# A change to a kernel

A Trainium2 kernel in Tile for eight cores. Each change is traced through the code before it is run; then its result is given, and at the end why.

## The inputs

From the reference program:

~~~python
D_MODEL = 1024
BATCH = 1
SEQ = 512
DEPTH = 1
D_RNN = D_MODEL
RNN_BLOCKS = 16
RNN_BLOCK_W = D_RNN // RNN_BLOCKS
CONV_W = 4
LRU_C = 8.0
HEAD_DIM = 64
N_Q_HEADS = D_MODEL // HEAD_DIM
N_KV_HEADS = 4
GQA_GROUP = N_Q_HEADS // N_KV_HEADS
WINDOW = 128
ATTN_BLOCK = WINDOW
ROPE_THETA = 10000.0
Q_W = N_Q_HEADS * HEAD_DIM
KV_W = N_KV_HEADS * HEAD_DIM
D_FF = 4 * D_MODEL
PLE_DIM = 256
NORM_EPS = 1e-6
IN_WIDTHS = [D_RNN, D_RNN, Q_W, KV_W, KV_W, D_MODEL, D_MODEL]
IN_TOTAL = int(sum(IN_WIDTHS))
SPLIT_IDX = [int(v) for v in np.cumsum(IN_WIDTHS)[:-1]]
kernel_name = 'hybrid_rglru_swa_sink_gated_block'
_drawn_inputs = setup_float32
def setup_float32(seed: int = 0) -> dict:
    key = jax.random.key(0)
    ks = jax.random.split(key, 24)
    f32 = jnp.float32
    L = DEPTH
    def nrm(k, shape, scale):
        return jax.random.normal(k, shape, f32) * scale
    u = jax.random.uniform(ks[10], (L, D_RNN), f32, minval=0.9, maxval=0.999)
    s_a = u ** (1.0 / LRU_C)
    lru_lambda = jnp.log(s_a) - jnp.log1p(-s_a)
    return {
        'x': nrm(ks[0], (BATCH, SEQ, D_MODEL), 1.0),
        'p': nrm(ks[1], (DEPTH, BATCH, SEQ, PLE_DIM), 1.0),
        'g_mix': 1.0 + nrm(ks[2], (L, D_MODEL), 0.02),
        'w_in': nrm(ks[3], (L, D_MODEL, IN_TOTAL), D_MODEL ** -0.5),
        'conv_w': nrm(ks[4], (L, CONV_W, D_RNN), CONV_W ** -0.5),
        'conv_b': nrm(ks[5], (L, D_RNN), 0.01),
        'w_rg': nrm(ks[6], (L, RNN_BLOCKS, RNN_BLOCK_W, RNN_BLOCK_W), RNN_BLOCK_W ** -0.5),
        'b_rg': nrm(ks[7], (L, D_RNN), 0.01),
        'w_ig': nrm(ks[8], (L, RNN_BLOCKS, RNN_BLOCK_W, RNN_BLOCK_W), RNN_BLOCK_W ** -0.5),
        'b_ig': nrm(ks[9], (L, D_RNN), 0.01),
        'lru_lambda': lru_lambda,
        'w_rnn_proj': nrm(ks[11], (L, D_RNN, D_MODEL), D_RNN ** -0.5),
        'q_gain': 1.0 + nrm(ks[12], (L, HEAD_DIM), 0.02),
        'k_gain': 1.0 + nrm(ks[13], (L, HEAD_DIM), 0.02),
        'sinks': nrm(ks[14], (L, N_Q_HEADS), 0.5),
        'w_attn_proj': nrm(ks[15], (L, Q_W, D_MODEL), Q_W ** -0.5),
        'w_out': nrm(ks[16], (L, D_MODEL, D_MODEL), D_MODEL ** -0.5),
        'g_mlp': 1.0 + nrm(ks[17], (L, D_MODEL), 0.02),
        'w_up': nrm(ks[18], (L, D_MODEL, D_FF), D_MODEL ** -0.5),
        'w_down': nrm(ks[19], (L, D_FF, D_MODEL), D_FF ** -0.5),
        'g_ple': 1.0 + nrm(ks[20], (L, D_MODEL), 0.02),
        'w_ple_gate': nrm(ks[21], (L, D_MODEL, D_MODEL), D_MODEL ** -0.5),
        'w_ple_proj': nrm(ks[22], (L, PLE_DIM, D_MODEL), PLE_DIM ** -0.5),
    }
def setup_float32(seed=0):
    import zlib
    import numpy as np
    out = dict(_drawn_inputs(seed))
    spreads = {}
    factors = {'g_mix': 7.687,
     'conv_b': 9.256,
     'b_rg': 57.987,
     'b_ig': 51.896,
     'q_gain': 8.0,
     'k_gain': 8.0,
     'sinks': 64.0,
     'g_mlp': 17.072,
     'g_ple': 200.0,
     'w_ple_gate': 29.144,
     'p': 8.0,
     'w_ple_proj': 8.0}
    for name, (base, spread) in spreads.items():
        noise = np.random.default_rng([zlib.crc32(name.encode()), seed]).standard_normal(out[name].shape)
        drawn = base * np.exp(spread * noise) if base else spread * noise
        out[name] = __import__('jax').numpy.asarray(drawn.astype(out[name].dtype))
    for name, factor in factors.items():
        out[name] = (out[name] * factor).astype(out[name].dtype)
    return out
def setup_inputs():
    return {k: jnp.asarray(v).astype(jnp.bfloat16) for k, v in setup_float32(0).items()}
~~~

## The kernel

This version passes the check below.

~~~python
import numpy as np
import concourse.bass as bass
import concourse.tile as tile
from concourse import mybir
from concourse.masks import make_identity
AF = mybir.ActivationFunctionType
ALU = mybir.AluOpType
AX = mybir.AxisListType
BF = mybir.dt.bfloat16
F32 = mybir.dt.float32
ALL = ("core_a", "core_b", "hbm")
GROUPS = [list(range(8))]
EPS = 1e-6
NEG = -1e30
def input_shard_spec():
    return {
        "x": (None, ALL, None),
        "conv_w": (None, None, ALL),
        "conv_b": (None, ALL),
        "w_rg": (None, ALL, None, None),
        "b_rg": (None, ALL),
        "w_ig": (None, ALL, None, None),
        "b_ig": (None, ALL),
        "lru_lambda": (None, ALL),
        "w_rnn_proj": (None, None, ALL),
        "sinks": (None, ALL),
        "w_attn_proj": (None, None, ALL),
        "w_out": (None, None, ALL),
        "g_mlp": (None, ALL),
        "w_up": (None, None, ALL),
        "w_down": (None, ALL, None),
        "g_ple": (None, ALL),
        "w_ple_gate": (None, None, ALL),
        "w_ple_proj": (None, None, ALL),
    }
def _tables():
    inv = 10000.0 ** (-np.arange(0, 64, 2, dtype=np.float32) / np.float32(64))
    ang = np.arange(512, dtype=np.float32)[:, None] * inv[None, :].astype(np.float32)
    c, s = np.cos(ang).astype(np.float32), np.sin(ang).astype(np.float32)
    both = np.stack([c.reshape(4, 128, 32), s.reshape(4, 128, 32)], 0)
    return np.ascontiguousarray(both.transpose(2, 0, 1, 3).reshape(128, 256))
def kernel(tc, ins, outs):
    nc = tc.nc
    out = outs[0]
    V, S, G, T = nc.vector, nc.scalar, nc.gpsimd, nc.tensor
    ET = mybir.EngineType
    table = nc.inline_tensor(_tables())
    with (
        tc.tile_pool(name="w", bufs=1) as wp,
        tc.tile_pool(name="ex", bufs=1) as xp,
        tc.tile_pool(name="sb", bufs=1) as sp,
        tc.tile_pool(name="tmp", bufs=2) as tp,
        tc.tile_pool(name="ps", bufs=1, space=bass.MemoryType.PSUM) as pp,
    ):
        ring = [1]
        def bank(name, b, shape=(128, 512), dt=F32):
            return pp.tile(list(shape), dt, name=name, tag=f"b{b}", bufs=1)
        def mm(name, shape=(128, 512), dt=F32):
            ring[0] += 1
            return bank(name, ring[0] % 6, shape, dt)
        def tps(name, shape=(128, 1024)):
            return pp.tile(list(shape), BF, name=name, tag="tp", bufs=2)
        def sb(name, shape, dt=F32):
            return sp.tile(list(shape), dt, name=name)
        xh = [xp.tile([128, 4, 8, 64], BF, name=f"xh{c}") for c in range(2)]
        xo = xp.tile([64, 8, 128], BF, name="xo")
        CH = ((0, 128), (128, 256), (256, 512))
        u_all, m_all, h_all = ([xp.tile([128, 8, hi - lo], BF, name=f"{n}_all{c}") for c, (lo, hi) in enumerate(CH)]
                               for n in "umh")
        o_all = [xp.tile([128, 8, 256], BF, name=f"o_all{c}") for c in range(2)]
        s1_all = [xp.tile([128, 8, 2], F32, name=f"s1_all{c}") for c in range(2)]
        d_all = [xp.tile([128, 8, 128], BF, name=f"d_all{t}") for t in range(4)]
        x2_all = [xp.tile([128, 8, 128], BF, name=f"x2_all{t}") for t in range(4)]
        s2_all = [xp.tile([128, 8, 1], F32, name=f"s2_all{t}") for t in range(4)]
        y_all = [xp.tile([128, 8, 128], BF, name=f"y_all{t}") for t in range(4)]
        shared = xh + [xo] + u_all + o_all + m_all + h_all + s1_all + d_all + x2_all + s2_all + y_all
        xs = sb("xs", (128, 512), BF)
        gmb = sb("gmb", (128, 512), BF)
        nc.sync.dma_start(out=xs[:], in_=ins["x"][0].rearrange("t (h c) -> h t c", h=2))
        nc.sync.dma_start(out=gmb[:], in_=ins["g_mix"][0].rearrange("(h c) -> h c", h=2).unsqueeze(1).broadcast_to([2, 64, 512]))
        pid = nc.scalar.partition_id()
        w_in = ins["w_in"][0]
        def cols(dst, start, n, eng):
            eng.dma_start(out=dst, in_=w_in[:, bass.ds(start, n)].rearrange("(k p) f -> p k f", p=128))
        wx, wg, wga, wgb = (wp.tile([128, 8, 128], BF, name=n) for n in ("wx", "wg", "wga", "wgb"))
        wqkv = wp.tile([128, 8, 256], BF, name="wqkv")
        cols(wx[:], pid * 128, 128, nc.scalar)
        cols(wqkv[:, :, 0:128], pid * 128 + 2048, 128, nc.scalar)
        wkv = w_in[:, 3072:3584].rearrange("(k p) (a f) -> p k a f", p=128, a=2)
        gain = sb("gain", (128, 2, 64), BF)
        nc.sync.dma_start(out=gain[:, 0, :], in_=ins["q_gain"][0:1, :].broadcast_to([128, 64]))
        nc.sync.dma_start(out=gain[:, 1, :], in_=ins["k_gain"][0:1, :].broadcast_to([128, 64]))
        tab = sb("tab", (128, 2, 4, 32))
        nc.sync.dma_start(out=tab[:].rearrange("p a t d -> p (a t d)"), in_=table[:, :])
        vec = sb("vec", (8, 128), BF)
        vec2 = sb("vec2", (2, 128), BF)
        wgs = sb("wgs", (128, 2, 64), BF)
        sink_b = sb("sink_b", (128, 2), BF)
        xt = sb("xt", (64, 8, 128), BF)
        idb = sb("idb", (128, 128), BF)
        onec = sb("onec", (128, 1))
        pm = sb("pm", (128, 2, 64))
        mhalf = sb("mhalf", (128, 6))
        zero = sb("zero", (128, 128), BF)
        v_sb = sb("v_sb", (128, 4, 65), BF)
        V.memset(zero[:], 0.0)
        epsc = sb("epsc", (128, 1))
        V.memset(epsc[:], EPS)
        V.memset(mhalf[:], -0.5)
        V.memset(onec[:], 1.0)
        oneb = sb("oneb", (128, 1), BF)
        V.memset(oneb[:], 1.0)
        one8 = sb("one8", (128, 8))
        V.memset(one8[:], 1.0)
        V.memset(v_sb[:, :, 64:65], 1.0)
        with tc.collective(
            replica_groups=GROUPS, sems=len(shared), shared_outs=[a[:] for a in shared]
        ) as cc, tc.manual_schedule(engines={ET.PE, ET.Activation, ET.DVE, ET.Pool, ET.SP}):
            sem = dict(zip([a.name for a in shared], cc.sems))
            def exchange(dst, src, **pattern):
                inc = cc.remote_dma_broadcast_einops(dst[:], src, remote_sem=sem[dst.name], **pattern)
                cc.wait_inc(sem[dst.name], inc, acquire=[dst[:]])
            def gather(dst, src):
                exchange(dst, src, repeat="R p f -> S p R f")
            def a2a(dst, src):
                exchange(dst, src, rearrange="R p S f -> S p R f")
            make_identity(nc, idb[:])
            for i, n in enumerate(("conv_b", "b_rg", "b_ig", "lru_lambda")):
                G.dma_start(out=vec[i:i + 1, :], in_=ins[n][0:1, :])
            G.dma_start(out=vec[4:8, :], in_=ins["conv_w"][0])
            G.dma_start(out=wgs[:, 0, :], in_=ins["w_rg"][0].rearrange("b i j -> (b i) j"))
            G.dma_start(out=wgs[:, 1, :], in_=ins["w_ig"][0].rearrange("b i j -> (b i) j"))
            G.dma_start(out=sink_b[:], in_=ins["sinks"][0:1, :].broadcast_to([128, 2]))
            dum = sb("dum", (128, 1))
            S.activation(dum[:], onec[:], AF.Sqrt)
            wps = bank("warm", 5)
            def spin(n):
                w = wps
                for i in range(n):
                    T.matmul(w[:, 0:128], zero[:], zero[:], start=True, stop=True)
            ssx = sb("ssx", (128, 1))
            jx = tp.tile([128, 512], BF, name="jx", bufs=1)
            V.tensor_tensor_reduce(out=jx[:], in0=xs[:], in1=xs[:], scale=1.0, scalar=0.0,
                                   op0=ALU.mult, op1=ALU.add, accum_out=ssx[:])
            for h in range(2):
                hs = slice(64 * h, 64 * h + 64)
                V.tensor_copy(pm[hs, :, :], idb[hs, hs].unsqueeze(1).broadcast_to([64, 2, 64]))
            sxp = bank("sxp", 0, (128, 1))
            spin(12)
            T.matmul(sxp[:], pm[:].rearrange("p a b -> p (a b)"), ssx[:], start=True, stop=True)
            rx = sb("rx", (128, 1))
            S.activation(rx[:], sxp[:], AF.Sqrt, scale=1.0 / 1024, bias=epsc[:])
            V.reciprocal(rx[:], rx[:])
            spin(9)
            hx = sb("hx", (128, 512), BF)
            hxT = [sb(f"hxT{c}", (128, 4, 64), BF) for c in range(2)]
            for c in range(2):
                cs = slice(256 * c, 256 * c + 256)
                V.scalar_tensor_tensor(out=hx[:, cs], in0=xs[:, cs], scalar=rx[:], in1=gmb[:, cs],
                                       op0=ALU.mult, op1=ALU.mult)
            for c in range(2):
                hps = tps(f"hps{c}", (128, 256))
                for j in range(2):
                    T.transpose(hps[:, 128 * j:128 * j + 128], hx[:, 256 * c + 128 * j:256 * c + 128 * j + 128], idb[:])
                V.tensor_copy(hxT[c][:].rearrange("p a b -> p (a b)"), hps[:])
                exchange(xh[c], hxT[c][:], repeat="R p c t -> S p c R t")
            G.memset(wqkv[0:1, 0, 128:129], 0.0)
            pid2 = nc.sync.partition_id()
            for a in range(2):
                nc.sync.dma_start(out=wqkv[:, :, 128 + 64 * a:192 + 64 * a],
                                  in_=wkv[:, :, a, bass.ds((pid2 // 2) * 64, 64)])
            cols(wg[:], pid2 * 128 + 1024, 128, nc.sync)
            cols(wga[:], pid2 * 128 + 3584, 128, nc.sync)
            cols(wgb[:], pid2 * 128 + 4608, 128, nc.sync)
            nc.sync.dma_start(out=xt[:].rearrange("p s f -> p (s f)"), in_=ins["x"][0])
            for i, n in enumerate(("g_mlp", "g_ple")):
                nc.sync.dma_start(out=vec2[i:i + 1, :], in_=ins[n][0:1, :])
            p_sb = sb("p_sb", (128, 4, 256), BF)
            nc.sync.dma_start(out=p_sb[:], in_=ins["p"][0, 0].rearrange("(t p) f -> p t f", p=128))
            def load_w(name, key, n, k=8):
                w = wp.tile([128, k, n], BF, name=name)
                nc.sync.dma_start(out=w[:], in_=ins[key][0].rearrange("(k p) f -> p k f", p=128))
                return w
            wpp = load_w("wpp", "w_ple_proj", 128, 2)
            wrp = load_w("wrp", "w_rnn_proj", 128)
            wap = load_w("wap", "w_attn_proj", 128)
            wo = load_w("wo", "w_out", 128)
            wu = load_w("wu", "w_up", 512)
            wd = wp.tile([128, 4, 1024], BF, name="wd")
            wd_in = ins["w_down"][0].rearrange("(k p) f -> p k f", p=128)
            nc.sync.dma_start(out=wd[:, 0:1, :], in_=wd_in[:, 0:1, :])
            wpg = wp.tile([128, 8, 128], BF, name="wpg")
            spin(10)
            hT = {}
            for c in range(2):
                for j in range(2):
                    for h in range(2):
                        hT[4 * h + 2 * c + j] = xh[c][:, 2 * j + h].rearrange("p r t -> p (r t)")
            KO = [0, 4, 1, 5, 2, 6, 3, 7]
            vps = tps("vps", (128, 8))
            T.transpose(vps[:], vec[:], idb[0:8, 0:8])
            spin(10)
            cv = sb("cv", (128, 10))
            sp_ = sb("sp_", (128, 1))
            hb = sb("hb", (128, 2))
            c8 = sb("c8", (128, 1))
            gq = sb("gq", (128, 2, 64))
            V.tensor_scalar(out=gq[:, 0, :], in0=gain[:, 0, :], scalar1=0.125, scalar2=None, op0=ALU.mult)
            V.tensor_copy(gq[:, 1, :], gain[:, 1, :])
            gn = sb("gn", (128, 2, 32))
            V.tensor_scalar(out=gn[:], in0=gq[:, :, 32:64], scalar1=-1.0, scalar2=None, op0=ALU.mult)
            rc = sb("rc", (128, 4, 3, 64))
            rs = sb("rs", (128, 4, 3, 64))
            for h, g in ((0, 0), (1, 0), (2, 1)):
                bc = [128, 4, 32]
                V.tensor_mul(rc[:, :, h, 0:32], tab[:, 0], gq[:, g:g + 1, 0:32].broadcast_to(bc))
                V.tensor_mul(rc[:, :, h, 32:64], tab[:, 0], gq[:, g:g + 1, 32:64].broadcast_to(bc))
                V.tensor_mul(rs[:, :, h, 0:32], tab[:, 1], gn[:, g:g + 1, :].broadcast_to(bc))
                V.tensor_mul(rs[:, :, h, 32:64], tab[:, 1], gq[:, g:g + 1, 0:32].broadcast_to(bc))
                if h == 0:
                    V.tensor_copy(cv[:, 0:8], vps[:])
                    V.tensor_scalar(out=hb[:], in0=cv[:, 1:3], scalar1=0.5, scalar2=None, op0=ALU.mult)
                    S.activation(sp_[:], cv[:, 3:4], AF.Softplus, scale=-1.0)
                    S.activation(dum[:], sp_[:], AF.Tanh)
            V.tensor_scalar(out=c8[:], in0=sp_[:], scalar1=-8.0, scalar2=None, op0=ALU.mult)
            sink = sb("sink", (128, 2, 2))
            nsink = sb("nsink", (128, 2, 2))
            V.tensor_copy(sink[:], sink_b[:].unsqueeze(1).broadcast_to([128, 2, 2]))
            V.tensor_scalar(out=nsink[:], in0=sink[:], scalar1=-1.0, scalar2=None, op0=ALU.mult)
            wrg, wig = sb("wrg", (128, 128), BF), sb("wig", (128, 128), BF)
            for w, i in ((wrg, 0), (wig, 1)):
                G.memset(w[:], 0.0)
                for b in range(2):
                    G.tensor_copy(w[64 * b:64 * b + 64, 64 * b:64 * b + 64], wgs[64 * b:64 * b + 64, i, :])
            mask = sb("mask", (128, 2, 128))
            G.memset(mask[:], 0.0)
            G.affine_select(out=mask[:, 0, :], in_=mask[:, 0, :], compare_op=ALU.is_ge, fill=NEG, base=-1,
                            pattern=[[1, 128]], channel_multiplier=-1)
            G.affine_select(out=mask[:, 1, :], in_=mask[:, 1, :], compare_op=ALU.is_ge, fill=NEG, base=0,
                            pattern=[[-1, 128]], channel_multiplier=1)
            def z_part(ps, w, ks):
                for k in ks:
                    T.matmul(ps[:], w[:, k, :], hT[k], start=(k == KO[0]), stop=(k == KO[-1]))
            qps_ = [bank(f"qkv{i}", 1 + i, (128, 2, 256)) for i in range(2)]
            def qkv_mm(p, i, ks):
                t = 2 * p + i
                for k in ks:
                    T.matmul(qps_[p][:, i, :], hT[k][:, t * 128:(t + 1) * 128], wqkv[:, k, :],
                             start=(i == 0 and k == KO[0]), stop=(i == 1 and k == KO[-1]))
            zx = bank("zx", 0)
            z_part(zx, wx, KO[:4])
            z_part(zx, wx, KO[4:])
            for i in range(2):
                qkv_mm(0, i, KO)
            qkv_mm(1, 0, KO[:4])
            xc = sb("xc", (128, 512))
            S.activation(xc[:], zx[:], AF.Identity, scale=cv[:, 7:8], bias=cv[:, 0:1])
            xcb = sb("xcb", (128, 512), BF)
            for d in range(1, 4):
                dst = xc if d < 3 else xcb
                V.scalar_tensor_tensor(out=dst[:, d:512], in0=zx[:, 0:512 - d], scalar=cv[:, 7 - d:8 - d],
                                       in1=xc[:, d:512], op0=ALU.mult, op1=ALU.add)
                if d == 2:
                    G.tensor_copy(xcb[:, 0:3], xc[:, 0:3])
            qT = sb("qT", (128, 4, 128), BF)
            kT = sb("kT", (128, 4, 128), BF)
            rq_, ro_ = {}, {}
            def qk_square(p):
                ps = qps_[p]
                sq = tp.tile([128, 6, 64], F32, name="sq")
                S.activation(sq[:].rearrange("p (a b) d -> p a (b d)", a=2), ps[:, :, 0:192], AF.Square)
                return sq
            def v_copy(p):
                S.activation(v_sb[:, 2 * p:2 * p + 2, 0:64], qps_[p][:, :, 192:256], AF.Copy)
            def qk_sum(p, sq):
                ss = tp.tile([128, 6], F32, name="ss")
                V.tensor_reduce(out=ss[:], in_=sq[:], axis=AX.X, op=ALU.add)
                rq = tp.tile([128, 2, 3], F32, name="rq")
                rq_[p] = rq
                ss_[p] = ss
                if p == 0:
                    k_rstd(0)
            ss_ = {}
            def k_rstd(p):
                rq, ss = rq_[p], ss_[p]
                rf = rq[:].rearrange("p a b -> p (a b)")
                G.tensor_scalar(out=rf, in0=ss[:], scalar1=1.0 / 64, scalar2=EPS, op0=ALU.mult, op1=ALU.add)
                G.tensor_tensor(out=rq[:, :, 2], in0=rq[:, :, 2], in1=mhalf[:, 0:2], op=ALU.pow)
            def q_rstd(p):
                rq = rq_[p]
                G.tensor_tensor(out=rq[:, :, 0:2], in0=rq[:, :, 0:2],
                                in1=mhalf[:, 0:4].rearrange("p (a b) -> p a b", a=2), op=ALU.pow)
            def rope_t1(p):
                t1 = tp.tile([128, 2, 3, 64], F32, name="t1")
                t2 = tp.tile([128, 2, 3, 64], F32, name="t2")
                qr = tp.tile([128, 2, 3, 64], BF, name="qr")
                ro_[p] = (t1, t2, qr)
                V.tensor_mul(t1[:], qps_[p][:, :, 0:192].rearrange("p t (h d) -> p t h d", h=3),
                             rc[:, 2 * p:2 * p + 2])
            def rope_t2(p, halves=(0, 1)):
                t1, t2, qr = ro_[p]
                ps = qps_[p][:, :, 0:192].rearrange("p t (h d) -> p t h d", h=3)
                ts_ = slice(2 * p, 2 * p + 2)
                for a in halves:
                    lo, hi = 32 * a, 32 - 32 * a
                    V.tensor_mul(t2[:, :, :, lo:lo + 32], ps[:, :, :, hi:hi + 32], rs[:, ts_, :, lo:lo + 32])
            def q_add(p):
                t1, t2, qr = ro_[p]
                V.tensor_add(qr[:, :, 0:2, :], t1[:, :, 0:2, :], t2[:, :, 0:2, :])
            def k_scale(p):
                t1, t2, qr = ro_[p]
                G.tensor_add(t1[:, :, 2, :], t1[:, :, 2, :], t2[:, :, 2, :])
                G.tensor_mul(qr[:, :, 2, :], t1[:, :, 2, :], rq_[p][:, :, 2:3].broadcast_to([128, 2, 64]))
            def q_T(p):
                t1, t2, qr = ro_[p]
                qps = tps(f"qps{p}", (128, 2, 128))
                for i in range(2):
                    T.transpose(qps[:, i, :], qr[:, i, 0:2, :].rearrange("p h d -> p (h d)"), idb[:])
                kq_[p] = [(qT, qps)]
            def k_T(p):
                t1, t2, qr = ro_[p]
                kps = tps(f"kps{p}", (128, 2, 128))
                for i in range(2):
                    for h in range(2):
                        T.transpose(kps[64 * h:64 * h + 64, i, :], qr[:, i, 2, :], idb[:])
                kq_[p].append((kT, kps))
            kq_ = {}
            def kq_copy(p, which=(0, 1)):
                for w in which:
                    dst, src = kq_[p][w]
                    V.tensor_copy(dst[:, 2 * p:2 * p + 2, :], src[:])
            s_, pb_, es_ = {}, {}, {}
            def scores(c):
                ss_ = []
                for h in range(2):
                    hs = slice(64 * h, 64 * h + 64)
                    sps = bank(f"sps{c}{h}", h, (128, 2, 256))
                    for i in range(2):
                        n = 2 * c + i
                        if n == 0:
                            T.matmul(sps[:, 0, 128:256], qT[hs, 0, :], kT[hs, 0, :], start=True, stop=True)
                        else:
                            T.matmul(sps[:, i, :], qT[hs, n, :], kT[hs, n - 1:n + 1, :].rearrange("p a b -> p (a b)"),
                                     start=True, stop=True)
                    ss_.append(sps)
                s_[c] = ss_
            mx_ = {}
            def max_i(c, i):
                if i == 0:
                    mx_[c] = (tp.tile([128, 2, 2], F32, name="mx"), tp.tile([128, 2, 2, 256], F32, name="sv"))
                mx, sv = mx_[c]
                for h in range(2):
                    lo = 128 if 2 * c + i == 0 else 0
                    V.tensor_tensor_reduce(out=sv[:, i, h, lo:256], in0=s_[c][h][:, i, lo:256],
                                           in1=mask[:].rearrange("p a b -> p (a b)")[:, lo:256],
                                           scale=1.0, scalar=NEG, op0=ALU.add, op1=ALU.max,
                                           accum_out=mx[:, i, h:h + 1])
            def max_fin(c, fill=(None, None)):
                mx, sv = mx_[c]
                nm = tp.tile([128, 2, 2], F32, name="nm")
                V.scalar_tensor_tensor(out=nm[:], in0=mx[:], scalar=-1.0, in1=rq_[c][:, :, 0:2],
                                       op0=ALU.mult, op1=ALU.mult)
                if fill[0]:
                    fill[0]()
                V.tensor_tensor(out=nm[:], in0=nm[:], in1=nsink[:], op=ALU.min)
                if fill[1]:
                    fill[1]()
                ea = tp.tile([128, 2, 2], F32, name="ea")
                V.tensor_add(ea[:], nm[:], sink[:])
                s_[c] = (sv, nm, ea)
            def exps(c):
                sv, nm, ea = s_[c]
                pb = tp.tile([128, 2, 2, 256], BF, name="pb")
                for i in range(2):
                    for h in range(2):
                        lo = 128 if 2 * c + i == 0 else 0
                        S.activation(pb[:, i, h, lo:256], sv[:, i, h, lo:256], AF.Exp, bias=nm[:, i, h:h + 1],
                                     scale=rq_[c][:, i, h:h + 1])
                S.activation(ea[:], ea[:], AF.Exp)
                pb_[c] = pb
            o_sb = [sb(f"o_sb{c}", (128, 256), BF) for c in range(2)]
            pT_s = {}
            def p_T(c, parts=(0, 1)):
                pb = pb_[c]
                if 0 in parts:
                    pT_s[c] = tp.tile([128, 2, 2, 2, 128], BF, name="pT")
                pT = pT_s[c]
                for i in parts:
                    lo = 1 if 2 * c + i == 0 else 0
                    pps = tps(f"pps{c}{i}", (128, 2, 2, 128))
                    for h in range(2):
                        for a in range(lo, 2):
                            T.transpose(pps[:, h, a, :], pb[:, i, h, a * 128:(a + 1) * 128], idb[:])
                    if c == 0:
                        V.tensor_copy(pT[:, i, :, lo:2, :], pps[:, :, lo:2, :])
                    else:
                        S.activation(pT[:, i, :, lo:2, :], pps[:, :, lo:2, :], AF.Copy)
            ops_ = {}
            def pv_mm(c):
                pT = pT_s[c]
                ops = bank(f"ops{c}", 2 - 2 * c, (128, 2, 2, 65))
                for i in range(2):
                    n = 2 * c + i
                    for h in range(2):
                        for a in range(1 if n == 0 else 0, 2):
                            T.matmul(ops[:, i, h, :], pT[:, i, h, a, :], v_sb[:, n - 1 + a, :],
                                     start=(a == 1 if n == 0 else a == 0), stop=(a == 1))
                ops_[c] = ops
            def pv_out(c):
                ops = ops_[c]
                ea = s_[c][2]
                den = tp.tile([128, 2, 2], F32, name="den")
                V.tensor_add(den[:], ops[:, :, :, 64], ea[:])
                V.reciprocal(den[:], den[:])
                ot = tp.tile([128, 2, 2, 64], BF, name="ot")
                V.tensor_mul(ot[:], ops[:, :, :, 0:64], den[:].unsqueeze(3).broadcast_to([128, 2, 2, 64]))
                ot_[c] = ot
            ot_ = {}
            otp_ = {}
            def o_T_mm(c):
                ot = ot_[c]
                otp = tps(f"otp{c}", (128, 2, 128))
                for i in range(2):
                    T.transpose(otp[:, i, :], ot[:, i].rearrange("p h d -> p (h d)"), idb[:])
                otp_[c] = otp
            def o_T(c):
                V.tensor_copy(o_sb[c][:], otp_[c][:].rearrange("p a b -> p (a b)"))
            sq0 = qk_square(0)
            v_copy(0)
            gr, gi = bank("gr", 3), bank("gi", 4)
            T.matmul(gr[:], wrg[:], xcb[:], start=True, stop=True)
            T.matmul(gi[:], wig[:], xcb[:], start=True, stop=True)
            qkv_mm(1, 0, KO[4:])
            qkv_mm(1, 1, KO)
            qk_sum(0, sq0)
            thr, thi = sb("thr", (128, 512)), sb("thi", (128, 512))
            S.activation(thr[:], gr[:], AF.Tanh, bias=hb[:, 0:1], scale=0.5)
            S.activation(thi[:], gi[:], AF.Tanh, bias=hb[:, 1:2], scale=0.5)
            a2 = sb("a2", (128, 512))
            S.activation(a2[:], thr[:], AF.Exp, bias=c8[:], scale=c8[:])
            sq1_ = qk_square(1)
            hm = thr
            av = a2
            bt = thi
            zg = bank("zg", 5)
            rope_t1(0)
            rope_t2(0)
            q_add(0)
            k_scale(0)
            q_T(0)
            kq_copy(0, (0,))
            V.tensor_scalar(out=hm[:], in0=a2[:], scalar1=1.0, scalar2=-1e-30, op0=ALU.subtract, op1=ALU.min)
            k_T(0)
            kq_copy(0, (1,))
            q_rstd(0)
            qk_sum(1, sq1_)
            k_rstd(1)
            z_part(zg, wg, KO[:2])
            scores(0)
            z_part(zg, wg, KO[2:])
            S.activation(av[:], a2[:], AF.Sqrt)
            S.activation(hm[:], hm[:], AF.Sqrt, scale=-0.25)
            rope_t1(1)
            max_i(0, 0)
            max_i(0, 1)
            max_fin(0, (lambda: rope_t2(1, (0,)), lambda: rope_t2(1, (1,))))
            q_add(1)
            k_scale(1)
            q_rstd(1)
            V.scalar_tensor_tensor(out=bt[:], in0=thi[:], scalar=1.0, in1=xcb[:], op0=ALU.add, op1=ALU.mult)
            G.tensor_mul(bt[:], bt[:], hm[:])
            exps(0)
            v_copy(1)
            zga, zgb = bank("zga", 3), bank("zgb", 4)
            z_part(zga, wga, KO[:4])
            q_T(1)
            k_T(1)
            kq_copy(1)
            scores(1)
            p_T(0, (0,))
            max_i(1, 0)
            z_part(zga, wga, KO[4:6])
            p_T(0, (1,))
            max_i(1, 1)
            z_part(zga, wga, KO[6:])
            pv_mm(0)
            pv_out(0)
            max_fin(1)
            gl = sb("gl", (128, 512))
            S.activation(gl[:], zg[:], AF.Square, scale=float(np.sqrt(0.044715)))
            z_part(zgb, wgb, KO[:2])
            o_T_mm(0)
            o_T(0)
            gather(o_all[0], o_sb[0][:])
            z_part(zgb, wgb, KO[2:])
            exps(1)
            def gelu_tanh(c):
                cs = slice(256 * c, 256 * c + 256)
                V.scalar_tensor_tensor(out=gl[:, cs], in0=gl[:, cs], scalar=1.0, in1=zg[:, cs], op0=ALU.add, op1=ALU.mult)
                S.activation(gl[:, cs], gl[:, cs], AF.Tanh, scale=float(np.sqrt(2 / np.pi)))
            hr = xc
            u_sb = sb("u_sb", (128, 512), BF)
            def lru_out(c):
                cs = slice(256 * c, 256 * c + 256)
                V.tensor_tensor_scan(hr[:, cs], av[:, cs], bt[:, cs], 0.0 if c == 0 else hr[:, 255:256],
                                     op0=ALU.mult, op1=ALU.add)
            def gelu_out(c):
                cs = slice(256 * c, 256 * c + 256)
                V.scalar_tensor_tensor(out=gl[:, cs], in0=gl[:, cs], scalar=1.0, in1=zg[:, cs], op0=ALU.add, op1=ALU.mult)
                V.scalar_tensor_tensor(out=u_sb[:, cs], in0=gl[:, cs], scalar=0.5, in1=hr[:, cs], op0=ALU.mult, op1=ALU.mult)
                for k, (lo, hi) in enumerate(CH):
                    if lo // 256 == c:
                        gather(u_all[k], u_sb[:, lo:hi])
            gelu_tanh(0)
            gelu_tanh(1)
            lru_out(0)
            gelu_out(0)
            lru_out(1)
            gelu_out(1)
            a2a(xo, xt[:])
            p_T(1)
            sdum = bank("sdum", 1)
            def spin2(n):
                for i in range(n):
                    T.matmul(sdum[:, 0:128], zero[:], zero[:], start=True, stop=True)
            pv_mm(1)
            pv_out(1)
            spin2(8)
            id2 = sb("id2", (64, 64), BF)
            V.tensor_scalar(out=id2[:], in0=idb[0:64, 0:64], scalar1=2.0, scalar2=None, op0=ALU.mult)
            gh = sb("gh", (128, 1))
            vps2 = tps("vps2", (128, 2))
            T.transpose(vps2[:], vec2[:], idb[0:2, 0:2])
            V.tensor_copy(cv[:, 8:10], vps2[:])
            V.tensor_scalar(out=gh[:], in0=cv[:, 8:9], scalar1=0.5, scalar2=None, op0=ALU.mult)
            sga, sgb = sb("sga", (128, 512)), sb("sgb", (128, 512))
            S.activation(sga[:], zga[:], AF.Tanh, scale=0.5)
            S.activation(sgb[:], zgb[:], AF.Tanh, scale=0.5)
            eh = sb("eh", (128, 4, 128))
            def embed():
                pT_ = sb("pT_", (128, 2, 512), BF)
                ps = mm("ptp", (128, 2, 512), BF)
                for k in range(2):
                    for t in range(4):
                        T.transpose(ps[:, k, t * 128:(t + 1) * 128], p_sb[:, t, k * 128:(k + 1) * 128], idb[:])
                S.activation(pT_[:], ps[:], AF.Copy)
                emb_.append(pT_)
            emb_ = []
            def embed_b():
                pT_ = emb_[0]
                eps_ = mm("eps")
                for t in range(4):
                    for k in range(2):
                        T.matmul(eps_[:, t * 128:(t + 1) * 128], pT_[:, k, t * 128:(t + 1) * 128], wpp[:, k, :],
                                 start=(k == 0), stop=(k == 1))
                S.activation(eh[:].rearrange("p t c -> p (t c)"), eps_[:], AF.Copy, scale=0.5)
            x1ps_ = {}
            m1_, m2_ = {}, {}
            def yb_mm(c):
                yb = mm(f"yb{c}", (128, 256))
                for r in range(8):
                    T.matmul(yb[:], wap[:, r, :], o_all[c][:, r, :], start=(r == 0), stop=(r == 7))
                m2 = tp.tile([128, 256], F32, name="m2")
                V.scalar_tensor_tensor(out=m2[:], in0=sgb[:, 256 * c:256 * c + 256], scalar=1.0, in1=yb[:],
                                       op0=ALU.add, op1=ALU.mult)
                m2_[c] = m2
            def ya_mm(c):
                lo, hi = CH[c]
                ya = mm(f"ya{c}", (128, hi - lo))
                for r in range(8):
                    T.matmul(ya[:], wrp[:, r, :], u_all[c][:, r, :], start=(r == 0), stop=(r == 7))
                m1 = sb(f"m1{c}", (128, hi - lo))
                V.scalar_tensor_tensor(out=m1[:], in0=sga[:, lo:hi], scalar=1.0, in1=ya[:],
                                       op0=ALU.add, op1=ALU.mult)
                m1_[c] = m1
            def merge(c):
                lo, hi = CH[c]
                mg = sb(f"mg{c}", (128, hi - lo), BF)
                V.tensor_add(mg[:], m1_[c][:], m2_[lo // 256][:, lo % 256:lo % 256 + hi - lo])
                gather(m_all[c], mg[:])
            def x1_id(c):
                lo, hi = CH[c]
                ps = mm(f"x1ps{c}", (128, hi - lo))
                for i in range((hi - lo) // 64):
                    T.matmul(ps[:, i * 64:(i + 1) * 64], xo[:, lo // 64 + i, :], id2[:], start=(i == 0), stop=False)
                x1ps_[c] = ps
            x1b = sb("x1b", (128, 512), BF)
            sq1 = sb("sq1", (128, 512), BF)
            def out_proj(c):
                lo, hi = CH[c]
                ps = x1ps_[c]
                for r in range(8):
                    T.matmul(ps[:], wo[:, r, :], m_all[c][:, r, :], start=False, stop=(r == 7))
                hg = sb(f"hg{c}", (128, hi - lo), BF)
                S.activation(hg[:], ps[:], AF.Copy, scale=gh[:])
                gather(h_all[c], hg[:])
            def x1_keep(c):
                lo, hi = CH[c]
                S.activation(sq1[:, lo:hi], x1ps_[c][:], AF.Square, scale=0.5)
                V.tensor_scalar(out=x1b[:, lo:hi], in0=x1ps_[c][:], scalar1=0.5, scalar2=None, op0=ALU.mult)
            def stats1(c):
                stp = mm(f"stp{c}", (128, 2))
                for i in range(2):
                    T.matmul(stp[:, i:i + 1], sq1[:, (2 * c + i) * 128:(2 * c + i + 1) * 128], oneb[:], start=True, stop=True)
                st = tp.tile([128, 2], F32, name="st")
                V.tensor_copy(st[:], stp[:])
                gather(s1_all[c], st[:])
            ff_ = [tp.tile([128, 4, 256], BF, name="ff") for c in range(2)]
            def up(c, ms):
                lo, hi = CH[c]
                ff = ff_[lo // 256]
                for m in ms:
                    ups = mm(f"ups{c}{m}", (128, hi - lo))
                    for r in range(8):
                        T.matmul(ups[:], wu[:, r, m * 128:(m + 1) * 128], h_all[c][:, r, :],
                                 start=(r == 0), stop=(r == 7))
                    rl = tp.tile([128, 256], F32, name="rl")
                    S.activation(rl[:, 0:hi - lo], ups[:], AF.Relu)
                    V.scalar_tensor_tensor(out=ff[:, m, lo % 256:lo % 256 + hi - lo], in0=ups[:], scalar=0.0,
                                           in1=rl[:, 0:hi - lo], op0=ALU.max, op1=ALU.mult)
            def rstd1(c):
                r1 = tp.tile([128, 2], F32, name="r1")
                V.tensor_reduce(out=r1[:], in_=s1_all[c][:].rearrange("p r t -> p t r"), axis=AX.X, op=ALU.add)
                V.tensor_scalar(out=r1[:], in0=r1[:], scalar1=1.0 / 1024, scalar2=EPS, op0=ALU.mult, op1=ALU.add)
                V.reciprocal(r1[:], r1[:])
                return r1
            def down(t, r1):
                i = t % 2
                ff = ff_[t // 2]
                dsb = tp.tile([128, 8, 128], BF, name="dsb")
                df = dsb[:].rearrange("p s f -> p (s f)")
                for lo, hi in ((0, 512), (512, 1024)) if t < 3 else ((0, 512), (512, 768), (768, 1024)):
                    dps = mm(f"dps{t}{lo}", (128, hi - lo))
                    for m in range(4):
                        T.matmul(dps[:], ff[:, m, i * 128:(i + 1) * 128], wd[:, m, lo:hi],
                                 start=(m == 0), stop=(m == 3))
                    if lo == 0 or hi == 768:
                        S.activation(df[:, lo:hi], dps[:], AF.Copy, scale=r1[:, i:i + 1])
                    else:
                        V.tensor_scalar(out=df[:, lo:hi], in0=dps[:], scalar1=r1[:, i:i + 1], scalar2=None,
                                        op0=ALU.mult)
                a2a(d_all[t], dsb[:])
            x2k_, xx_, gps_, r2_ = {}, {}, {}, {}
            dp_ = {}
            def pair(t, eng):
                dp = tp.tile([128, 4, 128], BF, name="dp")
                eng.tensor_tensor(out=dp[:], in0=d_all[t][:, 0:4, :], in1=d_all[t][:, 4:8, :], op=ALU.add)
                dp_[t] = dp
            def sum_mm(t):
                ts_ = slice(t * 128, (t + 1) * 128)
                d, n = (dp_[t], 4) if t in dp_ else (d_all[t], 8)
                xx = mm(f"xx{t}", (128, 128))
                T.matmul(xx[:], idb[:], x1b[:, ts_], start=True, stop=False)
                for r in range(n):
                    T.matmul(xx[:], d[:, r, :], idb[:], start=False, stop=(r == n - 1))
                xy = mm(f"xy{t}", (128, 128))
                T.matmul(xy[:], x1b[:, ts_], idb[:], start=True, stop=False)
                for r in range(n):
                    T.matmul(xy[:], idb[:], d[:, r, :], start=False, stop=(r == n - 1))
                xx_[t] = (xx, xy)
            def sum_out(t):
                xx, xy = xx_[t]
                x2g = tp.tile([128, 128], BF, name="x2g")
                V.tensor_scalar(out=x2g[:], in0=xx[:], scalar1=cv[:, 9:10], scalar2=None, op0=ALU.mult)
                gather(x2_all[t], x2g[:])
                jk = tp.tile([128, 128], F32, name="jk")
                st2 = tp.tile([128, 1], F32, name="st2")
                S.activation(jk[:], xy[:], AF.Square, accum_out=st2[:])
                gather(s2_all[t], st2[:])
            def keep(t):
                x2k = tp.tile([128, 128], F32, name="x2k", bufs=4)
                V.tensor_copy(x2k[:], xx_[t][1][:])
                x2k_[t] = x2k
            def gate_mm(t):
                gps = mm(f"gps{t}", (128, 128))
                for r in range(8):
                    T.matmul(gps[:], x2_all[t][:, r, :], wpg[:, r, :], start=(r == 0), stop=(r == 7))
                gps_[t] = gps
            def rstd2(t):
                r2 = tp.tile([128, 1], F32, name="r2", bufs=4)
                j2 = tp.tile([128, 8], F32, name="j2")
                V.tensor_tensor_reduce(out=j2[:], in0=s2_all[t][:].rearrange("p r t -> p (r t)"), in1=one8[:],
                                       scale=4.0 / 1024, scalar=4.0 * EPS, op0=ALU.mult, op1=ALU.add,
                                       accum_out=r2[:])
                G.tensor_tensor(out=r2[:], in0=r2[:], in1=mhalf[:, 0:1], op=ALU.pow)
                r2_[t] = r2
            th_ = {}
            def gate_th(t):
                th = tp.tile([128, 128], F32, name="th")
                S.activation(th[:], gps_[t][:], AF.Tanh, scale=r2_[t][:])
                th_[t] = th
            def gate_out(t):
                th = th_[t]
                V.scalar_tensor_tensor(out=th[:], in0=th[:], scalar=1.0, in1=eh[:, t, :], op0=ALU.add, op1=ALU.mult)
                yo = tp.tile([128, 128], BF, name="yo")
                V.tensor_add(yo[:], th[:], x2k_[t][:])
                gather(y_all[t], yo[:])
            def store(t):
                nc.sync.dma_start(out=out[0, t * 128:(t + 1) * 128, :],
                                  in_=y_all[t][:].rearrange("p r f -> p (r f)"))
            yb_mm(0)
            ya_mm(0)
            merge(0)
            o_T_mm(1)
            ya_mm(1)
            merge(1)
            o_T(1)
            gather(o_all[1], o_sb[1][:])
            x1_id(0)
            x1_id(1)
            embed()
            ya_mm(2)
            out_proj(0)
            out_proj(1)
            embed_b()
            yb_mm(1)
            merge(2)
            x1_keep(0)
            x1_keep(1)
            up(0, range(4))
            stats1(0)
            G.memset(wd[0:1, 1, 0:1], 0.0)
            nc.sync.dma_start(out=wd[:, 1:4, :], in_=wd_in[:, 1:4, :])
            G.memset(wpg[0:1, 0, 0:1], 0.0)
            nc.sync.dma_start(out=wpg[:], in_=ins["w_ple_gate"][0].rearrange("(k p) f -> p k f", p=128))
            up(1, range(4))
            x1_id(2)
            out_proj(2)
            r10 = rstd1(0)
            down(0, r10)
            x1_keep(2)
            down(1, r10)
            stats1(1)
            pair(0, G)
            up(2, range(4))
            pair(1, G)
            r11 = rstd1(1)
            sum_mm(0)
            sum_out(0)
            keep(0)
            down(2, r11)
            sum_mm(1)
            sum_out(1)
            keep(1)
            rstd2(0)
            down(3, r11)
            pair(2, V)
            gate_mm(0)
            gate_th(0)
            rstd2(1)
            gate_mm(1)
            gate_th(1)
            sum_mm(2)
            sum_out(2)
            gate_out(0)
            keep(2)
            sum_mm(3)
            sum_out(3)
            gate_out(1)
            rstd2(2)
            gate_mm(2)
            gate_th(2)
            store(0)
            keep(3)
            gate_out(2)
            store(1)
            rstd2(3)
            gate_mm(3)
            gate_th(3)
            gate_out(3)
            store(2)
            store(3)
~~~

## The check

Each version is built for the chip and then run in the instruction-level simulator with its race detector on. The run must end, and the outputs must be finite and agree with the reference within bounds. A version can fail by a data race, a semaphore race, a deadlock, NaN or inf, wrong values, a read of memory that it has not written, or a refusal by the build. The simulator fills memory that was never written with NaN and refuses most reads of bytes that still belong to an earlier tile. Tile gives a tile its slot at its first write; tiles of one tag take their slots in the order in which the code first writes them, while other ready work may be reordered; a deadlock over slots is found when the kernel is built.

## Change 1, to the kernel above

~~~diff
--- before.py
+++ after.py
@@ -391,14 +391,11 @@
                     for h in range(2):
                         for a in range(lo, 2):
                             T.transpose(pps[:, h, a, :], pb[:, i, h, a * 128:(a + 1) * 128], idb[:])
-                    if c == 0:
-                        V.tensor_copy(pT[:, i, :, lo:2, :], pps[:, :, lo:2, :])
-                    else:
-                        S.activation(pT[:, i, :, lo:2, :], pps[:, :, lo:2, :], AF.Copy)
+                    V.tensor_copy(pT[:, i, :, lo:2, :], pps[:, :, lo:2, :])
             ops_ = {}
             def pv_mm(c):
                 pT = pT_s[c]
-                ops = bank(f"ops{c}", 2 - 2 * c, (128, 2, 2, 65))
+                ops = bank("ops0", 2, (128, 2, 2, 65)) if c == 0 else mm("ops1", (128, 2, 2, 65))
                 for i in range(2):
                     n = 2 * c + i
                     for h in range(2):
@@ -471,29 +468,21 @@
             G.tensor_mul(bt[:], bt[:], hm[:])
             exps(0)
             v_copy(1)
+            gl = sb("gl", (128, 512))
+            S.activation(gl[:], zg[:], AF.Square, scale=float(np.sqrt(0.044715)))
             zga, zgb = bank("zga", 3), bank("zgb", 4)
             z_part(zga, wga, KO[:4])
             q_T(1)
+            kq_copy(1, (0,))
+            p_T(0, (0,))
             k_T(1)
-            kq_copy(1)
-            scores(1)
-            p_T(0, (0,))
-            max_i(1, 0)
+            kq_copy(1, (1,))
             z_part(zga, wga, KO[4:6])
             p_T(0, (1,))
-            max_i(1, 1)
             z_part(zga, wga, KO[6:])
+            scores(1)
             pv_mm(0)
-            pv_out(0)
-            max_fin(1)
-            gl = sb("gl", (128, 512))
-            S.activation(gl[:], zg[:], AF.Square, scale=float(np.sqrt(0.044715)))
-            z_part(zgb, wgb, KO[:2])
-            o_T_mm(0)
-            o_T(0)
-            gather(o_all[0], o_sb[0][:])
-            z_part(zgb, wgb, KO[2:])
-            exps(1)
+            z_part(zgb, wgb, KO[:4])
             def gelu_tanh(c):
                 cs = slice(256 * c, 256 * c + 256)
                 V.scalar_tensor_tensor(out=gl[:, cs], in0=gl[:, cs], scalar=1.0, in1=zg[:, cs], op0=ALU.add, op1=ALU.mult)
@@ -513,19 +502,23 @@
                         gather(u_all[k], u_sb[:, lo:hi])
             gelu_tanh(0)
             gelu_tanh(1)
+            pv_out(0)
+            o_T_mm(0)
+            z_part(zgb, wgb, KO[4:])
+            sga, sgb = sb("sga", (128, 512)), sb("sgb", (128, 512))
+            S.activation(sga[:], zga[:], AF.Tanh, scale=0.5)
             lru_out(0)
+            o_T(0)
+            gather(o_all[0], o_sb[0][:])
             gelu_out(0)
             lru_out(1)
             gelu_out(1)
+            S.activation(sgb[:], zgb[:], AF.Tanh, scale=0.5)
             a2a(xo, xt[:])
-            p_T(1)
-            sdum = bank("sdum", 1)
-            def spin2(n):
-                for i in range(n):
-                    T.matmul(sdum[:, 0:128], zero[:], zero[:], start=True, stop=True)
-            pv_mm(1)
-            pv_out(1)
-            spin2(8)
+            max_i(1, 0)
+            max_i(1, 1)
+            max_fin(1)
+            exps(1)
             id2 = sb("id2", (64, 64), BF)
             V.tensor_scalar(out=id2[:], in0=idb[0:64, 0:64], scalar1=2.0, scalar2=None, op0=ALU.mult)
             gh = sb("gh", (128, 1))
@@ -533,9 +526,6 @@
             T.transpose(vps2[:], vec2[:], idb[0:2, 0:2])
             V.tensor_copy(cv[:, 8:10], vps2[:])
             V.tensor_scalar(out=gh[:], in0=cv[:, 8:9], scalar1=0.5, scalar2=None, op0=ALU.mult)
-            sga, sgb = sb("sga", (128, 512)), sb("sgb", (128, 512))
-            S.activation(sga[:], zga[:], AF.Tanh, scale=0.5)
-            S.activation(sgb[:], zgb[:], AF.Tanh, scale=0.5)
             eh = sb("eh", (128, 4, 128))
             def embed():
                 pT_ = sb("pT_", (128, 2, 512), BF)
@@ -701,23 +691,27 @@
             yb_mm(0)
             ya_mm(0)
             merge(0)
-            o_T_mm(1)
             ya_mm(1)
             merge(1)
+            x1_id(0)
+            x1_id(1)
+            p_T(1, (0,))
+            p_T(1, (1,))
+            out_proj(0)
+            out_proj(1)
+            pv_mm(1)
+            pv_out(1)
+            embed()
+            ya_mm(2)
+            o_T_mm(1)
             o_T(1)
             gather(o_all[1], o_sb[1][:])
-            x1_id(0)
-            x1_id(1)
-            embed()
-            ya_mm(2)
-            out_proj(0)
-            out_proj(1)
+            x1_keep(0)
+            x1_keep(1)
+            up(0, range(4))
             embed_b()
             yb_mm(1)
             merge(2)
-            x1_keep(0)
-            x1_keep(1)
-            up(0, range(4))
             stats1(0)
             G.memset(wd[0:1, 1, 0:1], 0.0)
             nc.sync.dma_start(out=wd[:, 1:4, :], in_=wd_in[:, 1:4, :])
~~~

### Trace

1. Hunks in order.
 - `p_T`: the c=1 evacuation moves from ScalarE to VectorE. `ops1` moves from fixed b0 to `mm("ops1", ...)`, so `ring` gains a draw.
 - Middle section: `gl` and its Square move up. `kq_copy(1)` is split. `p_T(0, (0,))` moves between `q_T(1)` and `k_T(1)` (tag tp). `scores(1)` moves behind `zga`. `max_i(1, *)`, `max_fin(1)` and `exps(1)` move down. `zgb` is split 4+4.
 - gelu section: `pv_out(0)`, `o_T_mm(0)`, `o_T(0)` and `gather(o_all[0])` move in. `sga` and `sgb` come earlier.
 - `p_T(1)`, `sdum`, `spin2`, `pv_mm(1)` and `pv_out(1)` leave; the max and exp work for pair 1 takes their place.
 - Tail: `p_T(1)`, `out_proj(0/1)`, `pv_mm(1)`, `embed`, `ya_mm(2)`, `o_T_mm(1)`, `gather(o_all[1])`, `up(0)`, `embed_b` and `yb_mm(1)` are reordered.

2. Is the new VectorE evacuation legal? `V.tensor_copy(pT[:, i, :, lo:2, :], pps[:, :, lo:2, :])` has one PSUM input, bf16, and writes bf16 to SBUF. VectorE may read PSUM in any dtype. For c=1, `2*c+i` is 2 or 3, so lo is 0 and all of `pps` was written by four transposes. `p_T(1, (0,))` makes the `pT` tile because 0 is in parts, and `p_T(1, (1,))` reuses it. Legal and fully written.

3. Do the Python dictionaries hold at each new place? `q_T(1)` sets `kq_[1] = [(qT, qps)]`, so `kq_copy(1, (0,))` finds index 0. `k_T(1)` appends index 1, and `kq_copy(1, (1,))` follows. `scores(1)` sets `s_[1]` to the bank list. `max_i(1, 0)` indexes that list as `s_[c][h]`, and only `max_fin(1)` later replaces it with (sv, nm, ea). `exps(1)` comes after that, and `pv_out(1)` later takes `s_[1][2]`. `pv_out(0)` uses `s_[0][2]`, set long before. `gl`, `sga` and `sgb` are each created once, ahead of use.

4. Tag tp, two slots, in first-write order: kps0, qps1, pps00, kps1, pps01, otp0, vps2, pps10, pps11, otp1. Each needs the tile two back released.
 - pps00 needs kps0: `kq_copy(0, (1,))`, far earlier.
 - kps1 needs qps1: `kq_copy(1, (0,))`, which VectorE has before the pps00 copy. That copy waits only on transposes that TensorE has before kps1.
 - pps01 needs pps00, copied on VectorE before `kq_copy(1, (1,))`.
 - otp0 needs kps1, and vps2 needs pps01. Both are copied earlier.
 - pps10 needs otp0 (`o_T(0)`), pps11 needs vps2 (the `cv[:, 8:10]` copy), and otp1 needs pps10 (copied in `p_T`).
 Every releasing copy precedes, in code, the transposes that need it.

5. Fixed banks. b2: `ops0` follows `qkv1`, whose last readers are `rope_t2(1)` inside `max_fin(0)` and `v_copy(1)` on ScalarE, both printed before. b0/b1: `scores(1)` needs `max_i(0, *)`, printed before. b3/b4: `zga` and `zgb` follow `gr` and `gi`, read by the two Tanhs. b5: `zg` is complete at `z_part(zg, wg, KO[2:])`, which precedes the moved Square. No early overwrite appears.

6. Ring, starting at 1.
 - yb0 b2 needs ops0: `pv_out(0)`.
 - ya0 b3 needs zga: the `sga` Tanh, now earlier.
 - ya1 b4 needs zgb: the `sgb` Tanh.
 - x1ps0 b5 needs zg: `gelu_out(1)`.
 - x1ps1 b0 needs sps10, and ops1 b1 needs sps11: `max_i(1, 0)` and `max_i(1, 1)`, on VectorE before any `yb_mm` work.
 - ptp b2 needs yb0, and ya2 b3 needs ya0: read by their VectorE products.
 - ups00 b4 needs ya1, likewise.
 - ups01 b5 and ups02 b0 need x1ps0 and x1ps1. Their readers are the `hg` copies and `x1_keep(0/1)`; the code has both `x1_keep` calls before `up(0, range(4))`.
 - ups03 b1 needs ops1: `pv_out(1)`, before `embed`.
 - eps b2 needs ptp (the ScalarE copy in `embed`), and yb1 b3 needs ya2.
 - stp0 b4 needs ups00.
 - up(1) takes b5, b0, b1 and b2. Its last tile needs eps, read in `embed_b`.
 - x1ps2 b3 needs yb1, read in `yb_mm(1)`.
 Later tiles keep the passing order. Six draws always separate reuse, so the one-step rotation does not alter which tile waits for which.

7. Does any engine order close a circle? TensorE at `p_T(1, (0,))` waits for `exps(1)` on ScalarE. ScalarE there has Tanh of gl, `sga` and `sgb` before it, needing `zga` and `zgb`, which TensorE has already issued. `exps(1)` waits for `max_fin(1)` on VectorE, behind `gelu_out(1)`. VectorE's waits there are on the gl Tanhs, `bt` from GpSimd, otp0 and `scores(1)`, all earlier in code. `o_T_mm(0)` waits for `pv_out(0)`, which needs `pv_mm(0)`. All edges point backwards in the code.

8. Exchanges. Order in code: o0, u0, u1, u2, xo, m0, m1, h0, h1, o1, m2, s1. The change is that h0 and h1 go before o1. `hg` needs m0/m1, xo, `id2`, `wo` and `gh`, none of which depend on `o_all[1]`. `yb_mm(1)` reads `o_all[1]` after its gather; `merge(2)` needs that and `m1_[2]` from `ya_mm(2)`. Each destination has its own semaphore through `sem[dst.name]`, and the order is identical on all cores. The engine behind `cc.wait_inc` is not printed, but even a blocking wait in this order has its producers ahead of it.

9. Accumulation. `x1_id` opens b5 and b0 with `stop=False`; between it and `out_proj` only tp-bank transposes come, so a first-matmul clear there touches other banks. In `pv_mm(1)` each of four groups starts at a=0 and ends at a=1 before the next starts, so clearing the bank's bits costs nothing; the Trainium skill's PSUM page says bits are cleared, not data. `zgb` starts at KO[0] and stops at KO[-1] once, and its split parts cover all eight k values.

10. Removed pieces. `sdum` and `spin2` produce nothing that is read. `v_copy(1)` still precedes `pv_mm(1)`, which reads v_sb blocks 1 to 3. Tiles mx, sv, nm, ea, pb, pT, den and ot each appear twice with two buffers, so their slots suffice. SBUF does not grow.

11. Weighing: no fault was found. The riskiest new access is `ops1` written in b1 over `sps11`, with `ups03` on the same bank later. It is closed by `max_i(1, 1)` before and `pv_out(1)` before `up(0, range(4))`. The forecast is a pass; the remaining doubt lies in the unprinted exchange code.

Verdict before the run: it passes the check (chance of passing: 90 in 100).

### Result

The version passed the check.

## Why change 1 passed

A near version deadlocked:

~~~text
concourse.bass_interp.DeadlockException: Deadlock detected!
Tile ops1_702 (needed by I-703, InstMatmult from kernel.py::403) is waiting for a slot of tag 'b0' of pool 'ps' (bufs=1); all of that tag's slots are held by x1ps1_662.
If the tiles on a line above must be live at the same time, raise bufs= for their tag or give some of them another tag.
Core 0, ins I-704, InstMatmult from kernel.py::403 deadlocked waiting for instruction I-703, InstMatmult from kernel.py::403 to start in instruction I-704
Core 0, ins I-705, InstMatmult from kernel.py::403 deadlocked waiting for instruction I-704, InstMatmult from kernel.py::403 to start in instruction I-705
[cut]
~~~

From that version to this one:

~~~diff
--- before.py
+++ after.py
@@ -396,5 +396,5 @@
             def pv_mm(c):
                 pT = pT_s[c]
-                ops = bank(f"ops{c}", 2 - 2 * c, (128, 2, 2, 65))
+                ops = bank("ops0", 2, (128, 2, 2, 65)) if c == 0 else mm("ops1", (128, 2, 2, 65))
                 for i in range(2):
                     n = 2 * c + i
@@ -520,9 +520,4 @@
             max_fin(1)
             exps(1)
-            sdum = bank("sdum", 1)
-            def spin2(n):
-                for i in range(n):
-                    T.matmul(sdum[:, 0:128], zero[:], zero[:], start=True, stop=True)
-            spin2(8)
             id2 = sb("id2", (64, 64), BF)
             V.tensor_scalar(out=id2[:], in0=idb[0:64, 0:64], scalar1=2.0, scalar2=None, op0=ALU.mult)
~~~

The place that could most easily break is the PSUM slot of `ops1`, because `pv_mm(1)` now comes after `x1_id(0)`, `x1_id(1)`, `out_proj(0)` and `out_proj(1)`. The deciding rule is in the message: each bank tag has bufs=1, so a new tile waits until the holder's last reader is done.

In the near version `ops1` was fixed on b0 (`2 - 2 * c`). The ring puts x1ps1 on b0 as its fifth draw: yb0 b2, ya0 b3, ya1 b4, x1ps0 b5, x1ps1 b0. The message names exactly that pair. x1ps1's last readers are in `x1_keep(1)`. Its VectorE read stands behind `pv_out(1)`, which needs `ops1`, so the wait is circular. The message gives the pair; the circle is read from the code.

In this version `mm("ops1", ...)` takes the sixth draw, b1. Its holder there is sps11, last read by `max_i(1, 1)`, which VectorE has earlier. The next b1 tile is ups03, whose first write follows `pv_out(1)`.

In the kernel before the change the fixed b0 was safe because `pv_mm(1)` and `pv_out(1)` stood ahead of `x1_id(1)`.

The build and simulation passed; no chip run is shown.

The trace in hindsight. The forecast was right. Step 6 decided it: it recounted the ring and placed ops1 on b1, with sps11 before and ups03 after. Step 7 supplied the engine order that keeps the waits acyclic.

A recount gives the same banks through x1ps2 on b3, and the same tp pairs two tiles apart.

Step 8 rested on unprinted code ("The engine behind `cc.wait_inc` is not printed"). By default the call only declares the count and holds no engine, so its order argument held. Step 11's doubt about the exchange code is settled for the simulator by the pass.

To carry over. When a block that writes a fixed bufs=1 PSUM bank is moved in among tiles dealt from a ring, list the ring's draw for each neighbour, and check that the bank's holder has its last reader ahead of the moved block on every engine.
